# A change to a kernel

A Trainium2 kernel in raw Bass. Each change is traced through the code before it is run; then its result is given, and at the end why.

## The inputs

From the reference program:

~~~python
D_MODEL = 1024
BATCH = 1
SEQ = 512
DEPTH = 1
CHUNK = 64
D_MIX = D_MODEL
HGRN_WIDTH = D_MIX // 2
HGRN_EXPAND = 128
HGRN_HEADS = HGRN_WIDTH // HGRN_EXPAND
HGRN_DK = HGRN_EXPAND
HGRN_DV = HGRN_WIDTH // HGRN_HEADS
ATTN_WIDTH = D_MIX - HGRN_WIDTH
ATTN_HEAD_DIM = 64
ATTN_HEADS = ATTN_WIDTH // ATTN_HEAD_DIM
LEFT_CHUNKS = 8
BAND = (LEFT_CHUNKS + 1) * CHUNK
MAX_REL = 128
N_REL = 2 * MAX_REL + 1
N_GROUPS = 4
EXPERTS_PER_GROUP = 8
N_EXPERTS = N_GROUPS * EXPERTS_PER_GROUP
EXPERT_FF = D_MODEL // 4
TOP_K = 2
EPS = 1e-6
IN_SPLITS = [HGRN_WIDTH, 2 * HGRN_WIDTH, 3 * HGRN_WIDTH, 4 * HGRN_WIDTH,
             4 * HGRN_WIDTH + ATTN_WIDTH, 4 * HGRN_WIDTH + 2 * ATTN_WIDTH]
IN_COLS = 4 * HGRN_WIDTH + 3 * ATTN_WIDTH
kernel_name = "hymba_style_hgrn2_band_attn_hier_moe"
_drawn_inputs = setup_inputs
def setup_inputs(seed: int = 0) -> dict:
    key = jax.random.key(seed)
    ks = jax.random.split(key, 16)
    f32 = jnp.float32
    nrm = lambda k, shape, s: jax.random.normal(k, shape, f32) * s
    return {
        "x": nrm(ks[0], (BATCH, SEQ, D_MODEL), 1.0),
        "norm_mix_w": 1.0 + nrm(ks[1], (DEPTH, D_MODEL), 0.02),
        "w_in": nrm(ks[2], (DEPTH, D_MODEL, IN_COLS), D_MODEL ** -0.5),
        "hgrn_lower_bounds": nrm(ks[3], (DEPTH, HGRN_WIDTH), 0.5),
        "hgrn_gnorm_w": 1.0 + nrm(ks[4], (DEPTH, HGRN_WIDTH), 0.02),
        "attn_rel_bias": nrm(ks[5], (DEPTH, ATTN_HEADS, N_REL), 0.1),
        "attn_norm_w": 1.0 + nrm(ks[6], (DEPTH, ATTN_WIDTH), 0.02),
        "w_out": nrm(ks[7], (DEPTH, D_MIX, D_MODEL), D_MIX ** -0.5),
        "norm_ffn_w": 1.0 + nrm(ks[8], (DEPTH, D_MODEL), 0.02),
        "moe_w_group": nrm(ks[9], (DEPTH, D_MODEL, N_GROUPS), D_MODEL ** -0.5),
        "moe_w_expert": nrm(ks[10], (DEPTH, D_MODEL, N_EXPERTS), D_MODEL ** -0.5),
        "moe_w1": nrm(ks[11], (DEPTH, N_EXPERTS, D_MODEL, EXPERT_FF), D_MODEL ** -0.5),
        "moe_w3": nrm(ks[12], (DEPTH, N_EXPERTS, D_MODEL, EXPERT_FF), D_MODEL ** -0.5),
        "moe_w2": nrm(ks[13], (DEPTH, N_EXPERTS, EXPERT_FF, D_MODEL), EXPERT_FF ** -0.5),
        "final_norm_w": 1.0 + nrm(ks[14], (D_MODEL,), 0.02),
    }
def setup_inputs(seed=0):
    import zlib
    import numpy as np
    out = dict(_drawn_inputs(seed))
    spreads = {}
    factors = {'hgrn_gnorm_w': 9.393, 'final_norm_w': 8.257, 'attn_norm_w': 5.348, 'norm_ffn_w': 3.992}
    for name, (base, spread) in spreads.items():
        noise = np.random.default_rng([zlib.crc32(name.encode()), seed]).standard_normal(out[name].shape)
        drawn = base * np.exp(spread * noise) if base else spread * noise
        out[name] = __import__('jax').numpy.asarray(drawn.astype(out[name].dtype))
    for name, factor in factors.items():
        out[name] = (out[name] * factor).astype(out[name].dtype)
    return out
~~~

## The kernel

This version passes the check below. Parts that the changes do not touch are left out, as marked.

~~~python
from contextlib import ExitStack
import numpy as np
import concourse.bass as bass
from concourse import mybir
ALU = mybir.AluOpType
ACT = mybir.ActivationFunctionType
AX_X = mybir.AxisListType.X
F32 = mybir.dt.float32
I32 = mybir.dt.int32
U32 = mybir.dt.uint32
P = 128
T = 512
D = 1024
NT = T // P
KD = D // P
HW_ = 512
RH = 4
AH, AD = 8, 64
NREL = 257
# ... lines 20 to 32 stand in the diff
ARENA = 52800
GROUPS = ["f", "q", "v", "ak", "aq", "av", "g"]
GROUP_COL = {"q": 0, "f": 512, "v": 1024, "g": 1536, "aq": 2048, "ak": 2560, "av": 3072}
# ... lines 36 to 42 left out
        for half in range(2):
# ... lines 44 to 72 left out
        kind, i = step[0], step[1]
# ... lines 74 to 94 left out
def steps_after_recurrence():
# ... lines 96 to 107 left out
    for i in range(NT):
        at = 8 * i + 10
# ... lines 110 to 114 left out
        after = outs + 8
# ... lines 116 to 133 left out
def trunk(nc, x, w_in, w_out, rel_ext, vecs, w_route, norm_ffn, norm_final, w1, w3, w2, consts, out):
    ctx = ExitStack()
    with ctx:
        def sem(name):
            return ctx.enter_context(nc.semaphore(name))
        arena = ctx.enter_context(nc.sbuf_tensor("arena", [P, ARENA], F32))
        idx = ctx.enter_context(nc.sbuf_tensor("idx", [P, NCH], U32))
        pos_u = ctx.enter_context(nc.sbuf_tensor("pos_u", [P, NCH], U32))
        top_idx = ctx.enter_context(nc.sbuf_tensor("top_idx", [P, 16], U32))
        ctl = ctx.enter_context(nc.sbuf_tensor("ctl", [1, NE * (3 + MORE)], I32))
        PS = [ctx.enter_context(nc.psum_tensor(f"bank{b}", [P, 512], F32)) for b in range(8)]
        def part(at, size):
            return arena[:, at:at + size]
        xs = part(0, 4096).rearrange("p (i d) -> p i d", i=NT)
# ... lines 148 to 154 stand in the diff
        xn = [part(R + 2048, 1024), part(R + 3072, 1024)]
        kdT = part(R, 1536).rearrange("p (c n) -> p c n", c=3)
# ... lines 157 to 161 left out
        Q, K, S = 30720, 32768, 34816
# ... lines 163 to 166 left out
        Sasm = part(S, 2048).rearrange("p (b t) -> p b t", t=P)
        mixT = [part(K + 1024 * b, 1024).rearrange("p (k t) -> p k t", k=KD) for b in range(2)]
        h2T = [part(S + 1024 * b, 1024).rearrange("p (k t) -> p k t", k=KD) for b in range(2)]
        acc = part(36864, 512)
        V_, AQ, AK, AV = 37376, 39424, 41472, 43520
        vtok = part(V_, 2048).rearrange("p (c n) -> p c n", c=NT)
        h2tok = [part(V_, 1024), part(V_ + 1024, 1024)]
# ... lines 174 to 191 stand in the diff
        sm = 49664 + C_END + V_END + KD * 36 + 4
        small_at = [sm]
        def small(n):
            at = small_at[0]
            small_at[0] += n
            assert small_at[0] <= ARENA
            return part(at, n)
        ident, upper, ones_, iota = (cst[:, c:c + P] for c in (C_ID, C_UP, C_ONE, C_IOTA))
# ... lines 200 to 202 left out
        ebl = small(16)
        oss, ors = small(16), small(16)
        mx, rden = small(8), small(8)
        nmx, den, ams, ars = ([small(8) for b in range(2)] for n in range(4))
# ... lines 207 to 214 stand in the diff
        lg, gpad, gm8, goh, em, em8 = part(RW, 36), part(RW + 36, 8), part(RW + 44, 8), part(RW + 52, 4), part(RW + 56, 32), part(RW + 88, 8)
# ... lines 216 to 231 stand in the diff
        taken = [sem(f"bank_taken{b}") for b in range(8)]
        act_step, dve_step, pool_step = sem("act_step"), sem("dve_step"), sem("pool_step")
        x_sq, xn_done = sem("x_squares"), sem("xn_done")
        zprep_a, zprep_v = sem("gate_terms_act"), sem("gate_terms_dve")
        lv_sub, lv_exp, lv_mul = sem("level_diff"), sem("level_exp"), sem("level_operands")
        sasm_done = sem("scores_placed")
        o_sq, o_root, o_kept = sem("o_squares"), sem("o_root"), sem("o_kept")
        pr_max, pr_exp, pt_pe = sem("row_max"), sem("probs_exp"), sem("probs_transposed")
        at_ms, at_root, at_done = sem("att_squares"), sem("att_root"), sem("att_done")
# ... lines 241 to 252 stand in the diff
        def bank(name):
            return PS[PLAN[name][0]]
# ... lines 255 to 261 left out
        def wait_filled(eng, *name):
            b, n = PLAN[name]
            eng.wait_ge(filled[b], n + 1)
            return PS[b]
        def take(ins, *name):
            ins.then_inc(taken[PLAN[name][0]], 1)
        def wait_taken(eng, *name):
            b, n = PLAN[name]
            eng.wait_ge(taken[b], n + 1)
# ... lines 271 to 277 left out
        def expert_views(s):
            w = wslot[s]
            w13 = w[:, 0:2 * W13].rearrange("p (m k f) -> p m k f", m=2, k=KD)
# ... lines 281 to 286 stand in the diff
            chain(eng.tensor_scalar(u, in_, 1.0 / n, EPS, ALU.mult, ALU.add))
            chain(eng.tensor_scalar(y.bitcast(I32), u.bitcast(I32), -0.5, float(0x5F3759DF), ALU.mult, ALU.add))
            for step in range(3):
                chain(eng.tensor_tensor(w, y, y, ALU.mult))
# ... lines 291 to 298 left out
        def _(sp):
            def win(g, n):
                b = GROUP_BUF[g]
                sp.dma_start(ring[b], w_in_d[:, :, GROUP_COL[g]:GROUP_COL[g] + 512]).then_inc(win_in[b], 16)
            sp.dma_start(xs[:, 0, :], x_d[0]).then_inc(x_in[0], 16)
            sp.dma_start(cst, consts).then_inc(cst_in, 16)
            sp.dma_start(vec, vecs).then_inc(cst_in, 16)
            sp.dma_start(wr, w_route).then_inc(cst_in, 16)
            for i in range(1, NT):
# ... lines 308 to 313 stand in the diff
            win("av", 5)
            wait_filled(sp, "v", 3)
            win("g", 6)
            wait_filled(sp, "ak", 3)
            sp.dma_start(wout[0], w_out_d[:, :, 0:512]).then_inc(wout_in[0], 16)
            def expert(s, e, sem_):
                sp.dma_start(wslot[s][:, 0:W13], w1_d[e]).then_inc(sem_, 16)
                sp.dma_start(wslot[s][:, W13:2 * W13], w3_d[e]).then_inc(sem_, 16)
                sp.dma_start(expert_views(s)[1], w2_d[e]).then_inc(sem_, 16)
            wait_filled(sp, "aq", 3)
            bsrc = bass.AP(rel_ext.tensor, 0, [[1, P], [639, AH], [1, 512]])
            sp.dma_start(bias, bsrc).then_inc(bias_in, 16)
            wait_filled(sp, "o", 3)
            sp.dma_start(bc_ffn, norm_ffn.partition_broadcast(P)).then_inc(bc_in, 16)
            wait_filled(sp, "g", 3)
            sp.dma_start(wout[1], w_out_d[:, :, 512:1024]).then_inc(wout_in[1], 16)
            expert(0, 0, w_in_sem[0])
            def store_h2(i):
                sp.wait_ge(h2_done, i + 1)
                sp.dma_start(XN[i * P:(i + 1) * P, :], h2tok[i % 2]).then_inc(h2_out[i % 2], 16)
            store_h2(0)
            store_h2(1)
            sp.wait_ge(at_done, NT)
# ... lines 337 to 354 stand in the diff
            sp.wait_ge(out_sem, 16 * NT)
        @block.gpsimd
        def _(pool):
            pool.memset(acc, 1.0).then_inc(pool_step, 1)
            pool.wait_ge(pool_step, 1)
            pool.memset(acc.rearrange("p (c t) -> p c t", t=P)[:, :, 0:1], 0.0).then_inc(cleared, 1)
            pool.memset(Sasm, 0.0).then_inc(cleared, 1)
            steps = [1]
            def chain(ins):
                ins.then_inc(pool_step, 1)
                steps[0] += 1
                pool.wait_ge(pool_step, steps[0])
            for kind, i, *_ in STEPS:
# ... lines 368 to 373 left out
                if kind == "ffn_in":
                    pool.wait_ge(x2_sq, i + 1)
                    inverse_root(pool, chain, pool_scratch, 16, rstd2[:, i:i + 1], ssq2[:, i:i + 1], D).then_inc(x2_root, 1)
            pool.wait_ge(idx_done, 1)
            for b in range(2):
                pool.wait_ge(h2_out[b], 16 * NT // 2)
            pool.memset(xt[:, :, NA:SL], 0.0).then_inc(pads, 1)
            for c in range(NCH):
                if c >= 4:
# ... lines 383 to 395 stand in the diff
            for i in range(NT):
                pe.wait_ge(xn_done, i + 1)
# ... lines 398 to 422 left out
            def small_blocks(ps, lhs, rhs):
                for hc in range(16):
                    for j in range(4):
                        at = hc * P + 32 * j
# ... lines 427 to 434 left out
            def level(li):
                pe.wait_ge(lv_mul, li + 1)
                buf = L[li % 2]
                if li == 0:
                    for half in range(2):
                        ps = claim(pe, "level", 0, half)
                        for n in range(8):
                            at = (8 * half + n) * P
# ... lines 443 to 445 left out
                elif li == 1:
                    ps = claim(pe, "level", 1, 0)
                    for hc in range(16):
                        for j in range(2):
                            at = hc * P + 64 * j
# ... lines 451 to 481 left out
            def rec_out(c):
# ... lines 483 to 486 left out
                for h in range(RH):
                    last = pe.matmul(ps[:, h * P:(h + 1) * P], Sasm[:, 4 * h + c, :], vtok[:, c, h * P:(h + 1) * P],
                                     start=True, stop=c == 0)
                    if c:
                        at = (4 * h + c) * P
# ... lines 492 to 580 left out
            for c in range(NCH):
                pe.wait_ge(gat[c % 4], 16 * (c // 4 + 1))
                if c >= 2:
                    pe.wait_ge(xt_a, c - 1)
                    pe.wait_ge(xt_v, c - 1)
                for half in range(2):
                    for n in range(4):
# ... lines 588 to 657 stand in the diff
                return act.activation(out_, in_, f, **k)
            steps = [0]
            def chain(ins):
                ins.then_inc(act_step, 1)
                steps[0] += 1
                act.wait_ge(act_step, steps[0])
# ... lines 664 to 746 left out
            for step in STEPS:
# ... lines 748 to 764 left out
                if kind == "ffn_in":
                    wait_taken(act, "out", i, 0)
                    wait_taken(act, "out", i, 1)
                    if i >= 1:
                        act.wait_ge(x2_sq, i)
                    a(part(M + 1024 * i, 1024), xs[:, i, :], ACT.Square, accum_out=ssq2[:, i:i + 1]).then_inc(x2_sq, 1)
# ... lines 771 to 778 left out
                    act.wait_ge(r_exp_in, 2 * i + 2)
                    a(t4[:, 1:2], t4[:, 0:1], ACT.Exp).then_inc(r_exp, 1)
# ... lines 781 to 823 stand in the diff
                    act.wait_ge(f_sq, i)
                a(junk, xs[:, i, :], ACT.Square, accum_out=fssq[:, i:i + 1]).then_inc(f_sq, 1)
        @block.vector
        def _(v):
            steps = [0]
            def chain(ins):
                ins.then_inc(dve_step, 1)
                steps[0] += 1
                v.wait_ge(dve_step, steps[0])
# ... lines 833 to 835 left out
            for i in range(NT):
# ... lines 837 to 840 left out
                v.tensor_scalar(xn[i % 2], xs[:, i, :], rstd[:, i:i + 1], None, ALU.mult).then_inc(xn_done, 1)
# ... lines 842 to 847 left out
            v.tensor_tensor(lbw[:, 0:4], lb_in, lb_in, ALU.subtract).then_inc(zprep_v, 1)
# ... lines 849 to 851 left out
            v.tensor_tensor(lbw[:, 8:12], lbw[:, 8:12], lbw[:, 8:12], ALU.subtract).then_inc(zprep_v, 1)
# ... lines 853 to 858 left out
            v.scalar_tensor_tensor(L[1], L[0], 2.0, bcum, ALU.mult, ALU.add).then_inc(zprep_v, 1)
            v.wait_ge(zprep_a, 4)
            v.tensor_tensor(L[0], L[0], L[1], ALU.add).then_inc(zprep_v, 1)
            v.wait_ge(zprep_v, 4)
            v.tensor_tensor(L[1], bcum, L[0], ALU.add).then_inc(zprep_v, 1)
# ... lines 864 to 867 left out
            v.wait_ge(cleared, 1)
# ... lines 869 to 872 left out
            def diff(li):
# ... lines 874 to 878 left out
                v.tensor_tensor(l4[:, :, 1, :], b4[:, :, 1, :], mid, ALU.subtract).then_inc(lv_sub, 1)
            def operands(li):
# ... lines 881 to 884 left out
                v.tensor_tensor(l4[:, :, 1, :], l4[:, :, 1, :], q4[:, :, 1, :], ALU.mult).then_inc(lv_mul, 1)
            def masked(ps, m):
                w = cst[:, C_MASK + 32 * m:C_MASK + 32 * m + 32].unsqueeze(1).to_broadcast([P, 16, 32])
                return ps[:].rearrange("p (b t) -> p b t", t=32), w
            acc3 = acc.rearrange("p (b t) -> p b t", t=32)
# ... lines 890 to 895 stand in the diff
                                           ps[0:64, :].rearrange("p (b t) -> p b t", t=64)), "level", 0, half)
                elif li == 1:
                    ps = wait_filled(v, "level", 1, 0)
                    v.tensor_copy(Sasm[0:32, :, 32:64], ps[0:32, :].rearrange("p (b t) -> p b t", t=32))
# ... lines 900 to 907 left out
            v.wait_ge(cleared, 2)
# ... lines 909 to 922 left out
            v.tensor_tensor(L[1], L[1], qT, ALU.mult).then_inc(lv_mul, 1)
            wait_filled(v, "level", 6, 0)
            last_b = bv[:, :, P - 1:P].to_broadcast([P, 16, P])
            v.tensor_tensor(L[0].rearrange("p (n t) -> p n t", t=P), last_b, bv, ALU.subtract).then_inc(lv_sub, 1)
# ... lines 927 to 931 left out
            v.tensor_tensor(L[0], L[0], kT, ALU.mult).then_inc(lv_mul, 1)
            v.wait_ge(lv_mul, 9)
            for c in range(3):
# ... lines 935 to 937 left out
                else:
                    for h in range(RH):
                        ins = v.scalar_tensor_tensor(states[:, c, h * P:(h + 1) * P], states[:, c - 1, h * P:(h + 1) * P],
# ... lines 941 to 943 left out
            for c in range(NT):
# ... lines 945 to 947 left out
                v.sem_inc(o_kept, 1)
# ... lines 949 to 952 left out
            for step in STEPS:
                kind, i = step[0], step[1]
                if kind == "score":
# ... lines 956 to 964 left out
                    v.tensor_scalar(nmx[i % 2][:, h:h + 1], mx[:, h:h + 1], -1.0, None, ALU.mult).then_inc(pr_max, 1)
                if kind == "att_norm":
# ... lines 967 to 974 left out
                    v.tensor_reduce(ams[i % 2], att_sq.rearrange("p (h d) -> p h d", h=AH), AX_X, ALU.add).then_inc(at_ms, 1)
                if kind == "att_scale":
                    v.wait_ge(at_root, i + 1)
                    o3 = mixed[:, i, 512:1024].rearrange("p (h d) -> p h d", h=AH)
                    v.tensor_tensor(o3, o3, ars[i % 2].unsqueeze(2).to_broadcast([P, AH, AD]), ALU.mult).then_inc(at_done, 1)
# ... lines 980 to 997 left out
                if kind == "h2":
# ... lines 999 to 1004 left out
                    turn = "p (d k) -> p k d"
                    v.scalar_tensor_tensor(h2tok[i % 2].rearrange("p (k d) -> p k d", k=KD), xs[:, i, :].rearrange(turn, k=KD),
                                           rstd2[:, i:i + 1], bc_ffn.rearrange(turn, k=KD), ALU.mult, ALU.mult).then_inc(h2_done, 1)
# ... lines 1008 to 1010 left out
                if kind == "route":
# ... lines 1012 to 1022 left out
                    v.tensor_scalar(gex, lg[:, 0:NG], gm8[:, 0:1], None, ALU.subtract).then_inc(r_exp_in, 1)
# ... lines 1024 to 1027 left out
                    v.tensor_tensor(t4[:, 0:1], em8[:, 1:2], em8[:, 0:1], ALU.subtract).then_inc(r_exp_in, 1)
# ... lines 1029 to 1032 left out
                    v.tensor_tensor(A[:, i, :], A12[:, 0:32], A12[:, 32:64], ALU.add).then_inc(assign_done, 1)
                    v.wait_ge(r_exp, 2 * i + 2)
                    chain(v.tensor_scalar(t4[:, 2:3], t4[:, 1:2], 1.0, None, ALU.add))
                    chain(v.tensor_tensor(t4[:, 2:3], t4[:, 2:3], gsum, ALU.mult))
                    chain(v.reciprocal(gate[:, i, 0:1], t4[:, 2:3]))
# ... lines 1038 to 1044 stand in the diff
                    chain(v.tensor_copy(cnt, ps[:, NT * NE:(NT + 1) * NE]))
# ... lines 1046 to 1053 stand in the diff
                    chain(v.tensor_tensor(over, pos.unsqueeze(2).to_broadcast([P, NCH, 8]),
                                          edges.unsqueeze(1).to_broadcast([P, NCH, 8]), ALU.is_ge))
                    chain(v.tensor_reduce(chunk, over, AX_X, ALU.add))
                    chain(v.scalar_tensor_tensor(within, chunk, -float(P), pos, ALU.mult, ALU.add))
                    chain(v.tensor_tensor(onehot_c, iota[:, 0:NCH].unsqueeze(1).to_broadcast([P, NCH, NCH]),
                                          chunk.unsqueeze(2).to_broadcast([P, NCH, NCH]), ALU.is_equal))
                    chain(v.tensor_tensor(onehot_c, onehot_c, cst[:, C_TOK:C_TOK + NCH].unsqueeze(2).to_broadcast([P, NCH, NCH]), ALU.mult))
                    v.tensor_tensor(onehot_p, iota.unsqueeze(1).to_broadcast([P, NCH, P]),
                                    within.unsqueeze(2).to_broadcast([P, NCH, P]), ALU.is_equal).then_inc(oh_done, 1)
# ... lines 1063 to 1129 stand in the diff
                    v.wait_ge(bc2_in, 16)
                chain(v.scalar_tensor_tensor(xs[:, i, :], yin[2 * i], gate[:, i, 0:1], xs[:, i, :], ALU.mult, ALU.add))
                v.scalar_tensor_tensor(xs[:, i, :], yin[2 * i + 1], gate[:, i, 1:2], xs[:, i, :], ALU.mult, ALU.add).then_inc(f_sum, 1)
                v.wait_ge(f_sq, i + 1)
                root(frstd[:, i:i + 1], fssq[:, i:i + 1], D)
                v.scalar_tensor_tensor(xs[:, i, :], xs[:, i, :], frstd[:, i:i + 1], bc_fin, ALU.mult, ALU.mult).then_inc(f_done, 1)
# ... lines 1136 to 1176 left out
~~~

## The check

Each version is built for the chip and then run in the instruction-level simulator with its race detector on. The run must end, and the outputs must be finite and agree with the reference within bounds. A version can fail by a data race, a semaphore race, a deadlock, NaN or inf, wrong values, a read of memory that it has not written, or a refusal by the build. The simulator fills memory that was never written with NaN and refuses most reads of bytes that still belong to an earlier tile.

## Change 1, to the kernel above

~~~diff
--- before.py
+++ after.py
@@ -20,13 +20,15 @@
 NG, NE, EPG, FF = 4, 32, 8, 256
 NA = 2 * T
 NCH = NA // P
-WIN = 96
+WIN = 64
 MORE = (T - 1) // WIN
+EXTRA = NA // WIN
 SL = NA + WIN
 EPS = 1e-6
 NEG = -1e30
 HALVES = [64, 32, 16, 8, 4, 2, 1]
 WSLOTS = 4
+PEEL, BODY = 4, 4
 W13, W2, WE = KD * FF, 2 * D, 2 * KD * FF + 2 * D
 C_ID, C_UP, C_ONE, C_IOTA, C_MASK, C_TOK, C_END = 0, 128, 256, 384, 512, 704, 712
 V_MIX, V_LB, V_OUT, V_END = 0, 8, 12, 20
@@ -148,7 +150,7 @@
         ring = [part(4096 + 4096 * b, 4096).rearrange("p (k n) -> p k n", k=KD) for b in range(4)]
         hT = part(20480, 4096).rearrange("p (k t) -> p k t", k=KD)
         wout = [ring[3], part(20480, 4096).rearrange("p (k n) -> p k n", k=KD)]
-        wslot = [part(24576, WE), part(4096 + WE, WE), part(4096, WE), part(4096 + 2 * WE, WE)]
+        wslot = [part(24576, WE), part(4096 + WE, WE), part(4096, WE), part(39424, WE)]
         R = 24576
         bcum = part(R, 2048)
         L = [part(R + 2048, 2048), part(R + 4096, 2048)]
@@ -174,18 +176,19 @@
         aqT = part(AQ, 2048).rearrange("p (b t) -> p b t", b=4)
         akT = part(AK, 2048).rearrange("p (b t) -> p b t", b=4)
         avt = part(AV, 2048).rearrange("p (c n) -> p c n", c=NT)
-        XT_, YT_ = 30720, 30720 + KD * SL
+        XT_ = 30720
         xt = part(XT_, KD * SL).rearrange("p (k t) -> p k t", k=KD)
-        yt = part(YT_, KD * SL).rearrange("p (k t) -> p k t", k=KD)
-        xg = [part(YT_ + 1024 * b, 1024) for b in range(4)]
-        SC = YT_ + 4096
-        onehot_p = part(SC, 1024).rearrange("p (a t) -> p a t", a=NCH)
         M = 45568
         mixed = part(M, 4096).rearrange("p (i n) -> p i n", i=NT)
-        bc_fin = part(YT_ + KD * SL, 1024)
-        yrow = [part(XT_ + 1024 * b, 1024) for b in range(4)]
+        xg = [part(M + 1024 * b, 1024) for b in range(4)]
+        SC = M + 1024
+        onehot_p = part(SC, 1024).rearrange("p (a t) -> p a t", a=NCH)
+        xwin = [part(M + 512 * b, 512).rearrange("p (k t) -> p k t", k=KD) for b in range(3)]
+        y_rows = [part(M + 512 * (3 + b), 512) for b in range(3)]
+        gu = [part(M + 512 * 6 + 256 * b, 256) for b in range(3)]
+        bc_fin = part(XT_ + 1024, 1024)
         yin = [part(4096 + 1024 * n, 1024) for n in range(2 * NT)]
-        junk = part(XT_ + 4096, 1024)
+        junk = part(XT_, 1024)
         cst = part(49664, C_END)
         vec = part(49664 + C_END, V_END)
         wr = part(49664 + C_END + V_END, KD * 36).rearrange("p (k n) -> p k n", k=KD)
@@ -207,8 +210,8 @@
         ssq2, rstd2 = small(NT), small(NT)
         gate = small(8).rearrange("p (i k) -> p i k", k=2)
         expid = small(8)
-        sil = [small(2 * WIN) for b in range(3)]
-        hid = [small(2 * WIN) for b in range(3)]
+        sil = [small(2 * WIN).rearrange("p (j t) -> p j t", j=2) for b in range(3)]
+        hid = [small(2 * WIN).rearrange("p (j t) -> p j t", j=2) for b in range(3)]
         fssq, frstd = small(NT), small(NT)
         root_scratch, pool_scratch = small(12), small(48)
         RW = 36864
@@ -216,16 +219,19 @@
         gex, gsum, t4 = part(RW + 96, 4), part(RW + 100, 1), part(RW + 104, 8)
         A12 = part(RW + 112, 64)
         A = part(RW + 176, 128).rearrange("p (i e) -> p i e", i=NT)
-        S0 = SC + 1024
-        hot = part(S0, 256).rearrange("p (i k e) -> p i k e", i=NT, k=2)
-        hotw = part(S0 + 256, 256).rearrange("p (i k e) -> p i k e", i=NT, k=2)
-        cnt, incl, off = part(S0 + 512, 32), part(S0 + 544, 32), part(S0 + 576, 32)
-        pos, chunk, within = part(S0 + 608, 8), part(S0 + 616, 8), part(S0 + 624, 8)
-        edges = part(S0 + 632, 8)
-        over = part(S0 + 640, 64).rearrange("p (a n) -> p a n", a=NCH)
-        onehot_c = part(S0 + 704, 64).rearrange("p (a n) -> p a n", a=NCH)
+        S0 = 22528
+        hot, hotw, hot1 = (part(S0 + 256 * n, 256).rearrange("p (i k e) -> p i k e", i=NT, k=2) for n in range(3))
+        cnt, incl, off = (part(S0 + 768 + 32 * n, 32) for n in range(3))
+        pos, chunk, within, edges, rank, row, late, wl = (part(S0 + 864 + 8 * n, 8) for n in range(8))
+        wl = wl[:, 0:MORE]
+        over = part(S0 + 928, 64).rearrange("p (a n) -> p a n", a=NCH)
+        onehot_c = part(S0 + 992, 64).rearrange("p (a n) -> p a n", a=NCH)
+        tbl = part(S0 + 1056, NE * (3 + MORE))
+        tw = part(S0 + 1056 + NE * (3 + MORE), NE * MORE).rearrange("p (e w) -> p e w", w=MORE)
+        rest = part(S0 + 1056 + NE * (3 + 2 * MORE), NE)
+        assert S0 + 1056 + NE * (4 + 2 * MORE) <= 24576
         XN = nc.dram_tensor("h2_rows", [T, D], F32, kind="Internal").ap()
-        Y = nc.dram_tensor("expert_rows", [NA, D], F32, kind="Internal").ap()
+        Y = nc.dram_tensor("expert_rows", [(NE + EXTRA) * WIN, D], F32, kind="Internal").ap()
         x_in, cst_in, win_in = [sem(f"x_in{i}") for i in range(NT)], sem("cst_in"), [sem(f"win_in{b}") for b in range(4)]
         wout_in, bias_in, bc_in = [sem("wout_in0"), sem("wout_in1")], sem("bias_in"), sem("bc_in")
         filled = [sem(f"bank_filled{b}") for b in range(8)]
@@ -241,12 +247,16 @@
         x2_sq, x2_root = sem("x2_squares"), sem("x2_root")
         h2_done, h2_out = sem("h2_done"), [sem("h2_stored0"), sem("h2_stored1")]
         r_exp_in, r_exp, assign_done = sem("router_exp_in"), sem("router_exp"), sem("assign_done")
+        rows_done = sem("output_rows_known")
         oh_done, idx_done, ctl_done = sem("onehots_done"), sem("idx_done"), sem("windows_done")
         w_in_sem = [sem(f"expert_weights_in{s}") for s in range(WSLOTS)]
         gat, xg_turned, xt_a, xt_v, pads = [sem(f"rows_gathered{b}") for b in range(4)], sem("rows_transposed"), sem("xt_copied_act"), sem("xt_copied_dve"), sem("pads_cleared")
-        m_h, m_sil, m_hid, m_y, m_yc_a, m_yc_v = sem("up_products"), sem("silu_done"), sem("hidden_done"), sem("down_products"), sem("y_copied_act"), sem("y_copied_dve")
-        e_h, e_sil, e_hid, e_y, e_yc_a, e_yc_v = sem("more_up_products"), sem("more_silu_done"), sem("more_hidden_done"), sem("more_down_products"), sem("more_y_copied_act"), sem("more_y_copied_dve")
-        y_turned, y_row_a, y_row_v, y_out = sem("y_transposed"), sem("y_rows_copied_act"), sem("y_rows_copied_dve"), [sem(f"y_rows_stored{b}") for b in range(4)]
+        m_w, m_h, m_gu, m_t, m_sil, m_hid, m_y, m_yc = (sem(n) for n in (
+            "window_copied", "up_products", "gate_up_copied", "gate_up_transposed", "silu_done", "hidden_done", "down_products", "y_copied"))
+        e_w, e_h, e_gu, e_t, e_sil, e_hid, e_y, e_yc, e_out = (sem(n) for n in (
+            "more_window_copied", "more_up_products", "more_gate_up_copied", "more_gate_up_transposed", "more_silu_done",
+            "more_hidden_done", "more_down_products", "more_y_copied", "more_y_stored"))
+        y_out, y_clear = [sem(f"y_stored{b}") for b in range(2)], sem("spare_rows_cleared")
         f_in = [sem(f"token_rows_in{i}") for i in range(NT)]
         f_sum, f_sq, f_done, out_sem = sem("final_sum"), sem("final_squares"), sem("final_rows"), sem("out_stored")
         bc2_in, cleared = sem("final_norm_in"), sem("cleared")
@@ -281,6 +291,20 @@
             return w13, w[:, 2 * W13:WE].rearrange("p (j n) -> p j n", j=2)
         def first_of(eng, e):
             return eng.value_load(ctl[0:1, bass.ds(e, 1)], min_val=0, max_val=NA)
+        def at(r, j, n=BODY):
+            return j if r is None else r * n + j
+        def all_experts(eng, one):
+            for j in range(PEEL):
+                one(None, j)
+            with eng.Fori(0, (NE - PEEL) // BODY) as r:
+                for j in range(PEEL, PEEL + BODY):
+                    one(r, j)
+        def further_windows(eng, e, window):
+            count = eng.value_load(ctl[0:1, bass.ds(e + NE, 1)], min_val=0, max_val=MORE)
+            with eng.If(count > 0):
+                before = eng.value_load(ctl[0:1, bass.ds(e + 2 * NE, 1)], min_val=0, max_val=EXTRA)
+                with eng.Fori(0, count) as w:
+                    window(before, w, e)
         def inverse_root(eng, chain, scratch, width, out_, in_, n):
             m = out_.shape[-1]
             u, y, w = (scratch[:, width * b:width * b + m] for b in range(3))
@@ -308,6 +332,10 @@
                 sp.dma_start(xs[:, i, :], x_d[i]).then_inc(x_in[i], 16)
             for n in range(4):
                 win(GROUPS[n], n)
+            sp.wait_ge(cleared, 2)
+            for n in range(EXTRA * WIN // (2 * P)):
+                first = NE * WIN + n * 2 * P
+                sp.dma_start(Y[first:first + 2 * P].rearrange("(p r) d -> p (r d)", r=2), Sasm.rearrange("p b t -> p (b t)")).then_inc(y_clear, 16)
             wait_filled(sp, "f", 3)
             win("aq", 4)
             wait_filled(sp, "q", 3)
@@ -337,18 +365,26 @@
             expert(1, 1, w_in_sem[1])
             store_h2(2)
             expert(2, 2, w_in_sem[2])
+            expert(3, 3, w_in_sem[3])
             store_h2(3)
-            sp.wait_ge(x2_sq, NT)
+            def store_y(r, j):
+                sp.wait_ge(m_yc, at(r, j + 1))
+                for half in range(2):
+                    sp.dma_start(Y[bass.ds(at(r, WIN * j, WIN * BODY), WIN), half * 512:(half + 1) * 512],
+                                 y_rows[j % 2][half * WIN:(half + 1) * WIN, :]).then_inc(y_out[j % 2], 16)
+            def reload(r, j):
+                sp.wait_ge(m_y, at(r, j + 1))
+                expert(j % WSLOTS, at(r, j + WSLOTS), w_in_sem[j % WSLOTS])
+            for j in range(PEEL):
+                reload(None, j)
+                store_y(None, j)
+            with sp.Fori(0, (NE - PEEL) // BODY - 1) as r:
+                for j in range(PEEL, PEEL + BODY):
+                    reload(r, j)
+                    store_y(r, j)
+            for j in range(NE - BODY, NE):
+                store_y(None, j)
             sp.dma_start(bc_fin, norm_final.partition_broadcast(P)).then_inc(bc2_in, 16)
-            expert(3, 3, w_in_sem[3])
-            with sp.Fori(0, NE // WSLOTS - 1) as r:
-                for s in range(WSLOTS):
-                    sp.wait_ge(m_y, r * WSLOTS + s + 1)
-                    expert(s, r * WSLOTS + (WSLOTS + s), w_in_sem[s])
-            for c in range(NCH):
-                sp.wait_ge(y_row_a, c + 1)
-                sp.wait_ge(y_row_v, c + 1)
-                sp.dma_start(Y[c * P:(c + 1) * P, :], yrow[c % 4]).then_inc(y_out[c % 4], 16)
             for i in range(NT):
                 sp.wait_ge(f_done, i + 1)
                 sp.dma_start(out_d[i], xs[:, i, :]).then_inc(out_sem, 16)
@@ -383,13 +419,14 @@
                     pool.wait_ge(xg_turned, c - 3)
                 pool.indirect_dma_start(xg[c % 4], None, XN, bass.IndirectOffsetOnAxis(ap=idx[:, c:c + 1], axis=0),
                                         bounds_check=T - 1).then_inc(gat[c % 4], 16)
-            for b in range(4):
-                pool.wait_ge(y_out[b], 16 * NCH // 4)
+            pool.wait_ge(rows_done, 1)
+            for b in range(2):
+                pool.wait_ge(y_out[b], 16 * NE)
             for i in range(NT):
                 for k in range(2):
                     n = 2 * i + k
                     pool.indirect_dma_start(yin[n], None, Y, bass.IndirectOffsetOnAxis(ap=pos_u[:, n:n + 1], axis=0),
-                                            bounds_check=NA - 1).then_inc(f_in[i], 16)
+                                            bounds_check=(NE + EXTRA) * WIN - 1).then_inc(f_in[i], 16)
         @block.tensor
         def _(pe):
             pe.wait_ge(cst_in, 48)
@@ -588,70 +625,51 @@
                         k = 4 * half + n
                         last = pe.transpose(PS[4 * (c % 2) + half][:, n * P:(n + 1) * P], xg[c % 4][:, k * P:(k + 1) * P], ident)
                 last.then_inc(xg_turned, 1)
-            def up(ps, s, first, done):
+            def up(ps, s, xw, done):
                 w13, _ = expert_views(s)
-                for m in range(2):
-                    for j in range(2):
-                        for k in range(KD):
-                            at = (2 * m + j) * WIN
-                            last = pe.matmul(ps[:, at:at + WIN], w13[:, m, k, j * P:(j + 1) * P], xt[:, k, bass.ds(first, WIN)],
-                                             start=k == 0, stop=k == KD - 1)
+                for k in range(KD):
+                    for m in range(2):
+                        last = pe.matmul(ps[m * WIN:(m + 1) * WIN, 0:FF], xw[:, k, :], w13[:, m, k, :], start=k == 0, stop=k == KD - 1)
                 last.then_inc(done, 1)
-            def down(b0, h, s, done):
+            def turn(ps, g, done):
+                for j in range(2):
+                    last = pe.transpose(ps[:, j * P:(j + 1) * P], g[:, j * P:(j + 1) * P], ident)
+                last.then_inc(done, 1)
+            def down(ps, h, s, done):
                 _, w2v = expert_views(s)
-                for c in range(KD):
-                    for j in range(2):
-                        last = pe.matmul(PS[b0 + c // 4][:, (c % 4) * WIN:(c % 4 + 1) * WIN], w2v[:, j, c * P:(c + 1) * P],
-                                         h[:, j * WIN:(j + 1) * WIN], start=j == 0, stop=j == 1)
+                for j in range(2):
+                    for half in range(2):
+                        last = pe.matmul(ps[half * WIN:(half + 1) * WIN, :], h[:, j, :], w2v[:, j, half * 512:(half + 1) * 512],
+                                         start=j == 0, stop=j == 1)
                 last.then_inc(done, 1)
-            def more(e, s):
-                count = pe.value_load(ctl[0:1, bass.ds(e + NE, 1)], min_val=0, max_val=MORE)
-                with pe.If(count > 0):
-                    before = pe.value_load(ctl[0:1, bass.ds(e + 2 * NE, 1)], min_val=0, max_val=NCH + 3)
-                    with pe.Fori(0, count) as w:
-                        first = pe.value_load(ctl[0:1, bass.ds(e * MORE + w + 3 * NE, 1)], min_val=0, max_val=NA)
-                        up(PS[4], s, first, e_h)
-                        pe.wait_ge(e_hid, before + w + 1)
-                        down(5, hid[2], s, e_y)
-                        pe.wait_ge(e_yc_a, before + w + 1)
-                        pe.wait_ge(e_yc_v, before + w + 1)
-            pe.wait_ge(xt_a, NCH)
-            pe.wait_ge(xt_v, NCH)
-            pe.wait_ge(pads, 1)
+            def previous_down(r, j):
+                pe.wait_ge(m_hid, at(r, j))
+                if j >= 3:
+                    pe.wait_ge(m_yc, at(r, j - 2))
+                down(PS[4 + (j - 1) % 2], hid[(j - 1) % 2], (j - 1) % WSLOTS, m_y)
+            def one(r, j):
+                s = j % WSLOTS
+                pe.wait_ge(w_in_sem[s], at(r, 48 * (j // WSLOTS + 1), 48 * BODY // WSLOTS))
+                def window(before, w, e):
+                    pe.wait_ge(e_w, before + w + 1)
+                    up(PS[6], s, xwin[2], e_h)
+                    pe.wait_ge(e_gu, before + w + 1)
+                    turn(PS[7], gu[2], e_t)
+                    pe.wait_ge(e_hid, before + w + 1)
+                    down(PS[6], hid[2], s, e_y)
+                    pe.wait_ge(e_yc, before + w + 1)
+                further_windows(pe, at(r, j), window)
+                pe.wait_ge(m_w, at(r, j + 1))
+                if j >= 2:
+                    pe.wait_ge(m_gu, at(r, j - 1))
+                up(PS[j % 2], s, xwin[j % 2], m_h)
+                if j >= 1:
+                    previous_down(r, j)
+                pe.wait_ge(m_gu, at(r, j + 1))
+                turn(PS[2 + j % 2], gu[j % 2], m_t)
             pe.wait_ge(ctl_done, 1)
-            for e in range(WSLOTS):
-                pe.wait_ge(w_in_sem[e], 48)
-                more(e, e)
-                up(PS[e % 2], e, first_of(pe, e), m_h)
-                if e >= 1:
-                    pe.wait_ge(m_hid, e)
-                    if e >= 2:
-                        pe.wait_ge(m_yc_a, e - 1)
-                        pe.wait_ge(m_yc_v, e - 1)
-                    down(2, hid[(e - 1) % 2], e - 1, m_y)
-            with pe.Fori(1, NE // WSLOTS) as r:
-                for s in range(WSLOTS):
-                    pe.wait_ge(w_in_sem[s], r * 48 + 48)
-                    more(r * WSLOTS + s, s)
-                    up(PS[s % 2], s, first_of(pe, r * WSLOTS + s), m_h)
-                    pe.wait_ge(m_hid, r * WSLOTS + s)
-                    pe.wait_ge(m_yc_a, r * WSLOTS + (s - 1))
-                    pe.wait_ge(m_yc_v, r * WSLOTS + (s - 1))
-                    down(2, hid[(s - 1) % 2], (s - 1) % WSLOTS, m_y)
-            pe.wait_ge(m_hid, NE)
-            pe.wait_ge(m_yc_a, NE - 1)
-            pe.wait_ge(m_yc_v, NE - 1)
-            down(2, hid[1], WSLOTS - 1, m_y)
-            pe.wait_ge(m_yc_a, NE)
-            pe.wait_ge(m_yc_v, NE)
-            for c in range(NCH):
-                if c >= 2:
-                    pe.wait_ge(y_row_a, c - 1)
-                    pe.wait_ge(y_row_v, c - 1)
-                for half in range(2):
-                    for n in range(4):
-                        last = pe.transpose(PS[4 * (c % 2) + half][:, n * P:(n + 1) * P], yt[:, 4 * half + n, c * P:(c + 1) * P], ident)
-                last.then_inc(y_turned, 1)
+            all_experts(pe, one)
+            previous_down(None, NE)
         @block.scalar
         def _(act):
             def a(out_, in_, f, **k):
@@ -781,43 +799,42 @@
             for c in range(NCH):
                 act.wait_ge(xg_turned, c + 1)
                 a(xt[:, 4:8, c * P:(c + 1) * P], PS[4 * (c % 2) + 1][:].rearrange("p (k t) -> p k t", k=4), ACT.Copy).then_inc(xt_a, 1)
-            def y_copy(b0, first, done):
-                a(yt[:, 0:4, bass.ds(first, WIN)], PS[b0][:, 0:4 * WIN].rearrange("p (k t) -> p k t", k=4), ACT.Copy).then_inc(done, 1)
-            def more(e):
-                count = act.value_load(ctl[0:1, bass.ds(e + NE, 1)], min_val=0, max_val=MORE)
-                with act.If(count > 0):
-                    before = act.value_load(ctl[0:1, bass.ds(e + 2 * NE, 1)], min_val=0, max_val=NCH + 3)
-                    with act.Fori(0, count) as w:
-                        act.wait_ge(e_h, before + w + 1)
-                        a(sil[2], PS[4][:, 0:2 * WIN], ACT.Silu).then_inc(e_sil, 1)
-                        first = act.value_load(ctl[0:1, bass.ds(e * MORE + w + 3 * NE, 1)], min_val=0, max_val=NA)
-                        act.wait_ge(e_y, before + w + 1)
-                        y_copy(5, first, e_yc_a)
+            def keep_y(r, j):
+                act.wait_ge(m_y, at(r, j + 1))
+                if j >= 2:
+                    act.wait_ge(y_out[j % 2], at(r, 32 * (j // 2), 16 * BODY))
+                a(y_rows[j % 2], PS[4 + j % 2][:], ACT.Copy).then_inc(m_yc, 1)
+            def one(r, j):
+                def window(before, w, e):
+                    act.wait_ge(e_h, before + w + 1)
+                    a(gu[2], PS[6][:, 0:FF], ACT.Copy).then_inc(e_gu, 1)
+                    act.wait_ge(e_t, before + w + 1)
+                    a(sil[2], PS[7][:, 0:2 * P].rearrange("p (j m t) -> p j m t", j=2, m=2)[:, :, 0, :], ACT.Silu).then_inc(e_sil, 1)
+                    act.wait_ge(e_y, before + w + 1)
+                    a(y_rows[2], PS[6][:], ACT.Copy).then_inc(e_yc, 1)
+                    act.wait_ge(e_yc, before + w + 1)
+                    row = nc.s_assert_within((before + w) * WIN + NE * WIN, NE * WIN, (NE + EXTRA - 1) * WIN,
+                                             skip_runtime_bounds_check_because="1024 assignments make fewer than 16 further windows")
+                    for half in range(2):
+                        act.dma_start(Y[bass.ds(row, WIN), half * 512:(half + 1) * 512],
+                                      y_rows[2][half * WIN:(half + 1) * WIN, :]).then_inc(e_out, 16)
+                    act.wait_ge(e_out, (before + w) * 32 + 32)
+                further_windows(act, at(r, j), window)
+                act.wait_ge(m_h, at(r, j + 1))
+                if j >= 2:
+                    act.wait_ge(m_t, at(r, j - 1))
+                a(gu[j % 2], PS[j % 2][:, 0:FF], ACT.Copy).then_inc(m_gu, 1)
+                if j >= 1:
+                    keep_y(r, j - 1)
+                act.wait_ge(m_t, at(r, j + 1))
+                if j >= 2:
+                    act.wait_ge(m_hid, at(r, j - 1))
+                a(sil[j % 2], PS[2 + j % 2][:, 0:2 * P].rearrange("p (j m t) -> p j m t", j=2, m=2)[:, :, 0, :],
+                  ACT.Silu).then_inc(m_sil, 1)
+            act.wait_ge(y_clear, 16 * EXTRA * WIN // (2 * P))
             act.wait_ge(ctl_done, 1)
-            for e in range(WSLOTS):
-                more(e)
-                act.wait_ge(m_h, e + 1)
-                a(sil[e % 2], PS[e % 2][:, 0:2 * WIN], ACT.Silu).then_inc(m_sil, 1)
-                if e >= 1:
-                    first = first_of(act, e - 1)
-                    act.wait_ge(m_y, e)
-                    y_copy(2, first, m_yc_a)
-            with act.Fori(1, NE // WSLOTS) as r:
-                for s in range(WSLOTS):
-                    more(r * WSLOTS + s)
-                    act.wait_ge(m_h, r * WSLOTS + s + 1)
-                    a(sil[s % 2], PS[s % 2][:, 0:2 * WIN], ACT.Silu).then_inc(m_sil, 1)
-                    first = first_of(act, r * WSLOTS + (s - 1))
-                    act.wait_ge(m_y, r * WSLOTS + s)
-                    y_copy(2, first, m_yc_a)
-            first = first_of(act, NE - 1)
-            act.wait_ge(m_y, NE)
-            y_copy(2, first, m_yc_a)
-            for c in range(NCH):
-                act.wait_ge(y_turned, c + 1)
-                if c >= 4:
-                    act.wait_ge(y_out[c % 4], 16)
-                a(yrow[c % 4][:, 512:1024], PS[4 * (c % 2) + 1][:], ACT.Copy).then_inc(y_row_a, 1)
+            all_experts(act, one)
+            keep_y(None, NE - 1)
             for i in range(NT):
                 act.wait_ge(f_sum, i + 1)
                 if i:
@@ -890,6 +907,7 @@
             tmp3 = part(M, 512).rearrange("p (b t) -> p b t", t=32)
             def place(li):
                 if li == 0:
+                    v.wait_ge(y_clear, 16 * EXTRA * WIN // (2 * P))
                     for half in range(2):
                         ps = wait_filled(v, "level", 0, half)
                         take(v.tensor_copy(Sasm[0:64, 8 * half:8 * half + 8, 64:128],
@@ -1038,7 +1056,7 @@
                     chain(v.tensor_tensor(gate[:, i, 1:2], gate[:, i, 0:1], t4[:, 1:2], ALU.mult))
                 if kind == "sort":
                     i8 = iota[:, 0:NE].unsqueeze(1).unsqueeze(1).to_broadcast([P, NT, 2, NE])
-                    chain(v.tensor_tensor(hot, i8, expid.rearrange("p (i k) -> p i k", k=2).unsqueeze(3).to_broadcast([P, NT, 2, NE]),
+                    chain(v.tensor_tensor(hot1, i8, expid.rearrange("p (i k) -> p i k", k=2).unsqueeze(3).to_broadcast([P, NT, 2, NE]),
                                           ALU.is_equal))
                     chain(v.tensor_scalar(edges, iota[:, 1:9], float(P), None, ALU.mult))
                     ps = wait_filled(v, "rank")
@@ -1046,8 +1064,8 @@
                     chain(v.tensor_tensor_scan(incl, ones_[:, 0:NE], cnt, 0.0, ALU.mult, ALU.add))
                     chain(v.tensor_tensor(off, incl, cnt, ALU.subtract))
                     rank4 = ps[:, 0:NT * NE].rearrange("p (i e) -> p i e", i=NT).unsqueeze(2).to_broadcast([P, NT, 2, NE])
-                    take(v.tensor_tensor(hotw, hot, rank4, ALU.mult), "rank")
-                    chain(v.tensor_tensor(hot, hot, off.unsqueeze(1).unsqueeze(1).to_broadcast([P, NT, 2, NE]), ALU.mult))
+                    take(v.tensor_tensor(hotw, hot1, rank4, ALU.mult), "rank")
+                    chain(v.tensor_tensor(hot, hot1, off.unsqueeze(1).unsqueeze(1).to_broadcast([P, NT, 2, NE]), ALU.mult))
                     wait_taken(v, "rank")
                     chain(v.tensor_tensor(hotw, hotw, hot, ALU.add))
                     chain(v.tensor_reduce(pos, hotw.rearrange("p i k e -> p (i k) e"), AX_X, ALU.add))
@@ -1063,67 +1081,61 @@
                     ps = wait_filled(v, "list")
                     take(v.tensor_copy(idx[:], ps[:, 0:NCH]), "list")
                     wait_taken(v, "list")
-                    v.tensor_copy(pos_u[:], pos).then_inc(idx_done, 1)
-                    n1, o1 = cnt[0:1], off[0:1]
-                    W0 = SC
-                    tbl = part(W0, NE * (3 + MORE))[0:1]
-                    tw = part(W0 + NE * (3 + MORE), NE * MORE)[0:1].rearrange("p (e w) -> p e w", w=MORE)
-                    wl = part(W0 + NE * (3 + 2 * MORE), MORE)[0:1]
-                    rest = part(W0 + NE * (3 + 2 * MORE) + 8, NE)[0:1]
-                    chain(v.tensor_copy(tbl[:, 0:NE], o1))
-                    chain(v.tensor_scalar(wl, iota[0:1, 1:1 + MORE], float(WIN), None, ALU.mult))
-                    wlb = wl.unsqueeze(1).to_broadcast([1, NE, MORE])
-                    chain(v.tensor_tensor(tw, n1.unsqueeze(2).to_broadcast([1, NE, MORE]), wlb, ALU.is_gt))
+                    v.sem_inc(idx_done, 1)
+                    chain(v.tensor_copy(tbl[:, 0:NE], off))
+                    chain(v.tensor_scalar(wl, iota[:, 1:1 + MORE], float(WIN), None, ALU.mult))
+                    wlb = wl.unsqueeze(1).to_broadcast([P, NE, MORE])
+                    chain(v.tensor_tensor(tw, cnt.unsqueeze(2).to_broadcast([P, NE, MORE]), wlb, ALU.is_gt))
                     chain(v.tensor_reduce(tbl[:, NE:2 * NE], tw, AX_X, ALU.add))
-                    chain(v.tensor_tensor_scan(rest, ones_[0:1, 0:NE], tbl[:, NE:2 * NE], 0.0, ALU.mult, ALU.add))
+                    chain(v.tensor_tensor_scan(rest, ones_[:, 0:NE], tbl[:, NE:2 * NE], 0.0, ALU.mult, ALU.add))
                     chain(v.tensor_tensor(tbl[:, 2 * NE:3 * NE], rest, tbl[:, NE:2 * NE], ALU.subtract))
-                    chain(v.tensor_scalar(rest, n1, -float(WIN), None, ALU.add))
-                    st = tbl[:, 3 * NE:].rearrange("p (e w) -> p e w", w=MORE)
-                    chain(v.tensor_tensor(tw, rest.unsqueeze(2).to_broadcast([1, NE, MORE]), wlb, ALU.min))
-                    chain(v.tensor_tensor(st, tw, o1.unsqueeze(2).to_broadcast([1, NE, MORE]), ALU.add))
-                    v.tensor_copy(ctl[:], tbl).then_inc(ctl_done, 1)
+                    chain(v.tensor_tensor(tbl[:, 3 * NE:].rearrange("p (e w) -> p e w", w=MORE), wlb,
+                                          off.unsqueeze(2).to_broadcast([P, NE, MORE]), ALU.add))
+                    v.tensor_copy(ctl[:], tbl[0:1]).then_inc(ctl_done, 1)
+                    chain(v.tensor_tensor(hotw, hot1, off.unsqueeze(1).unsqueeze(1).to_broadcast([P, NT, 2, NE]), ALU.mult))
+                    chain(v.tensor_reduce(rank, hotw.rearrange("p i k e -> p (i k) e"), AX_X, ALU.add))
+                    chain(v.tensor_tensor(rank, pos, rank, ALU.subtract))
+                    chain(v.tensor_tensor(hotw, hot1, tbl[:, 2 * NE:3 * NE].unsqueeze(1).unsqueeze(1).to_broadcast([P, NT, 2, NE]), ALU.mult))
+                    chain(v.tensor_reduce(row, hotw.rearrange("p i k e -> p (i k) e"), AX_X, ALU.add))
+                    chain(v.tensor_scalar(row, row, float(NE - 1), None, ALU.add))
+                    chain(v.tensor_tensor(row, row, expid, ALU.subtract))
+                    chain(v.tensor_scalar(late, rank, float(WIN), None, ALU.is_ge))
+                    chain(v.tensor_tensor(row, row, late, ALU.mult))
+                    chain(v.tensor_tensor(row, row, expid, ALU.add))
+                    chain(v.scalar_tensor_tensor(row, row, float(WIN), rank, ALU.mult, ALU.add))
+                    v.tensor_copy(pos_u[:], row).then_inc(rows_done, 1)
             for c in range(NCH):
                 v.wait_ge(xg_turned, c + 1)
                 v.tensor_copy(xt[:, 0:4, c * P:(c + 1) * P], PS[4 * (c % 2)][:].rearrange("p (k t) -> p k t", k=4)).then_inc(xt_v, 1)
             def hidden(ps, b, done):
-                v.tensor_tensor(hid[b], sil[b], ps[:, 2 * WIN:4 * WIN], ALU.mult).then_inc(done, 1)
-            def y_copy(b0, first, done):
-                v.tensor_copy(yt[:, 4:8, bass.ds(first, WIN)], PS[b0 + 1][:, 0:4 * WIN].rearrange("p (k t) -> p k t", k=4)).then_inc(done, 1)
-            def more(e):
-                count = v.value_load(ctl[0:1, bass.ds(e + NE, 1)], min_val=0, max_val=MORE)
-                with v.If(count > 0):
-                    before = v.value_load(ctl[0:1, bass.ds(e + 2 * NE, 1)], min_val=0, max_val=NCH + 3)
-                    with v.Fori(0, count) as w:
-                        v.wait_ge(e_sil, before + w + 1)
-                        hidden(PS[4], 2, e_hid)
-                        first = v.value_load(ctl[0:1, bass.ds(e * MORE + w + 3 * NE, 1)], min_val=0, max_val=NA)
-                        v.wait_ge(e_y, before + w + 1)
-                        y_copy(5, first, e_yc_v)
+                v.tensor_tensor(hid[b], sil[b], ps[:, 0:2 * P].rearrange("p (j m t) -> p j m t", j=2, m=2)[:, :, 1, :],
+                                ALU.mult).then_inc(done, 1)
+            def copy_window(b, first, done):
+                v.tensor_copy(xwin[b], xt[:, :, bass.ds(first, WIN)]).then_inc(done, 1)
+            def previous_hidden(r, j):
+                v.wait_ge(m_sil, at(r, j))
+                if j >= 3:
+                    v.wait_ge(m_y, at(r, j - 2))
+                hidden(PS[2 + (j - 1) % 2], (j - 1) % 2, m_hid)
+            def one(r, j):
+                def window(before, w, e):
+                    copy_window(2, v.value_load(ctl[0:1, bass.ds(e * MORE + w + 3 * NE, 1)], min_val=0, max_val=NA), e_w)
+                    v.wait_ge(e_sil, before + w + 1)
+                    hidden(PS[7], 2, e_hid)
+                further_windows(v, at(r, j), window)
+                first = first_of(v, at(r, j))
+                if j >= 2:
+                    v.wait_ge(m_h, at(r, j - 1))
+                copy_window(j % 2, first, m_w)
+                if j >= 1:
+                    previous_hidden(r, j)
+            for c in range(NCH):
+                v.wait_ge(xt_v, c + 1)
+            v.wait_ge(xt_a, NCH)
+            v.wait_ge(pads, 1)
             v.wait_ge(ctl_done, 1)
-            for e in range(WSLOTS):
-                more(e)
-                v.wait_ge(m_sil, e + 1)
-                hidden(PS[e % 2], e % 2, m_hid)
-                if e >= 1:
-                    first = first_of(v, e - 1)
-                    v.wait_ge(m_y, e)
-                    y_copy(2, first, m_yc_v)
-            with v.Fori(1, NE // WSLOTS) as r:
-                for s in range(WSLOTS):
-                    more(r * WSLOTS + s)
-                    v.wait_ge(m_sil, r * WSLOTS + s + 1)
-                    hidden(PS[s % 2], s % 2, m_hid)
-                    first = first_of(v, r * WSLOTS + (s - 1))
-                    v.wait_ge(m_y, r * WSLOTS + s)
-                    y_copy(2, first, m_yc_v)
-            first = first_of(v, NE - 1)
-            v.wait_ge(m_y, NE)
-            y_copy(2, first, m_yc_v)
-            for c in range(NCH):
-                v.wait_ge(y_turned, c + 1)
-                if c >= 4:
-                    v.wait_ge(y_out[c % 4], 16)
-                v.tensor_copy(yrow[c % 4][:, 0:512], PS[4 * (c % 2)][:]).then_inc(y_row_v, 1)
+            all_experts(v, one)
+            previous_hidden(None, NE)
             for i in range(NT):
                 v.wait_ge(f_in[i], 32)
                 if i == 0:
~~~

### Trace

1. The hunks, in order.
 - Constants: `WIN` 64, so `MORE` = 511//64 = 7, `SL` = 1088, `EXTRA` = 16; `PEEL`, `BODY` = 4.
 - Layout: `wslot[3]`, `xt`, `xg`, `onehot_p`, `xwin`, `y_rows`, `gu`, `bc_fin`, `junk`; `sil`/`hid` as `[P,2,64]`; sort scratch at `S0` = 22528; `Y` grows to 3072 rows.
 - Semaphores: `m_*`, `e_*`, `y_out` (2), `y_clear`, `rows_done`; helpers `at`, `all_experts`, `further_windows`.
 - SP: four zero stores into `Y`, `expert(3, 3)` earlier, `store_y`/`reload` loops, `bc_fin` later.
 - Pool: waits and bound of the last gathers.
 - PE, ACT, DVE: a new expert pipeline on banks 0-5, further windows on 6-7; `place(0)` waits `y_clear`; the sort computes `row`.

2. Space. `WE` = 2*2048 + 2048 = 6144. Slots: 24576..30720, 10240..16384, 4096..10240, 39424..45568. `xt` is 30720 + 8*1088 = 39424, meeting slot 3 exactly. `S0`: 22528+1056 = 23584, `tbl` 320 to 23904, `tw` 224 to 24128, `rest` 32 to 24160, below 24576. In M: `xwin` to 47104, `y_rows` to 48640, `gu` to 49408, below 49664. `sil` and `hid` shrink, so the `small` area shrinks. No new overlap among simultaneous buffers.

3. Do the reused bytes still have readers? Slot 3 covers AQ, AK and AV; `expert(3, 3)` follows `sp.wait_ge(at_done, NT)`, after the last attention output. `S0` lies in `wout[1]`; `hot1` is written in the sort, after DVE's routing of all tiles, hence after the output products. `onehot_p` at M+1024 overlaps ACT's square scratch for i=1; Pool waits `x2_sq` before `x2_root`, which feeds `h2`; the printed lines omit DVE's wait, but `rstd2` is read there. `xg[1]` overlaps `onehot_p`: `sem_inc(idx_done, 1)` comes after `wait_taken(v, "list")`, when PE's list product is finished and `idx` copied. A bare increment is not a completion signal by itself, as the Trainium skill's PSUM page warns, but the wait just before it supplies completion. Closed.

4. Zero stores. SP waits `cleared` >= 2, which needs both Pool memsets. Four DMAs of 256 rows, each 128 x 2048 from `Sasm`: 1024 rows, semaphore 64. `place(0)` waits 16*1024//256 = 64 before writing `Sasm`, and ACT waits 64 before any further-window store. Nothing Pool does before `cleared` needs SP, so no cycle. Whether hidden lines write `Sasm` before level 0 is not shown; level 0 is the first level placed.

5. Sort. `cnt`, `off` and `hot1` are full-partition. With e's further windows counted in `tbl[NE:2NE]`, `before` is the exclusive scan. For rank < 64, `late`=0 and row = 64e + rank. For rank 130, the value is (before+31-e+e)*64+130 = (32+before+1)*64+2: further window w=1, position 2. That matches the ACT store row (before+w)*64 + 2048. Starts are off + 64(w+1), matching `wlb + off`. Is `hot` still one-hot when needed? `hot1` is not overwritten; `hot` holds the product. `take`'s write to `hotw` is awaited by `wait_taken`. Further windows total below 1024/64 = 16, so row stays within (47)*64. Starts above NA sit in unused table entries only.

6. PE products. `up` writes `ps[0:64,0:256]` and `ps[64:128,0:256]` interleaved over k. Does the second `start` clear the first group? The Trainium skill's PSUM page puts the zero region at bank × written quadrants; 0-1 and 2-3 are disjoint. `down` uses the same halves with 512 columns, one bank. The turned bank, viewed `(j m t)`, gives gate at m=0 and up at m=1; `hid[:, j, :]` is `[128,64]`, matching `w2v[:, j]`. Shapes agree.

7. Pipeline, j=0,1,2. DVE copies `xwin[0]` after `xt_v`, `xt_a` and `pads`; `m_w`=1. PE `up` bank 0, ACT copies `gu[0]`, PE turns into bank 2, ACT Silu gives `m_sil`=1. At j=1 DVE copies `xwin[1]` before `previous_hidden` (`m_sil`>=1), PE runs `up` on bank 1, waits `m_hid`>=1, then down(0) on bank 4; ACT copies `gu[1]`, then `keep_y(0)` on `m_y`>=1. j=2: bank 0 waits `m_gu`>=1, `xwin[0]` waits `m_h`>=1, `gu[0]` waits `m_t`>=1, `sil[0]` waits `m_hid`>=1. Each guards the j-2 user. Bank 2 reuse by `turn` is covered by `previous_down`'s `m_hid`>=2. At j=3, down(2) on bank 4 waits `m_yc`>=1 and `hid[0]` waits `m_y`>=1: right.

8. Can it hang? At iteration j each engine needs only results of j-1 or earlier steps of j: `m_hid`>=j needs Silu(j-1), which needs turn(j-1), at the end of PE's previous trip. Middle trip r=1, j=7 is expert 11: PE weight wait 96+48 = 144 for slot 3, third load, right. Last trip r=6, j=7 is 31; tails use 32 and 31. Loads: SP's body runs six trips, last index 5*4+7+4 = 31. Stores: 4+24+4 = 32.

9. Output buffers. `keep_y(None,2)` waits `y_out[0]`>=32, both halves of store 0. r=1, j=8-1=7 passed as `keep_y(1,6)`: expert 10, 32*3+64 = 160 = five earlier stores on buffer 0, right. Only one store pair per semaphore is in flight, so increments cannot mix. Pool waits 512 = 16 stores of 32 on each. ACT's own `e_out` wait precedes later `m_yc`, so Pool is ordered after further windows too. The gathers into 4096..12288 follow every down product through `m_yc`.

10. Further windows. DVE `xwin[2]`, PE bank 6, ACT `gu[2]`, bank 7, Silu, hidden, down on bank 6 after `e_gu`, copy, store. DVE may copy the next window after `e_hid`; the earlier `up` finished before `e_sil`. The next `up` waits `e_w` and PE already waited `e_yc`. ACT cannot refill `y_rows[2]` before `e_out` reaches its full multiple of 32. All three engines take windows of j before their main step j, in agreement.

11. Startup reuse of banks 0,1,4,5 from row transposes: `m_w` comes after DVE's `xt_v` and `xt_a` waits, which cover both readers. `xwin` and `gu` over `xg` follow all eight `xg_turned`. `bc_fin` over `xt` follows SP's wait of `m_yc` = 32, hence every window copy. `pads` is now awaited by DVE alone, the sole `xt` reader; `xt` stripes at 1024..1088 are finite.

12. Is a row read unwritten? First windows fill 2048 rows whole and zeros fill the other 1024. New operands are legal: PSUM reached only by PE, ACT and DVE, DMAs from SBUF, dynamic offsets through loaded registers. `at` as a helper name is shadowed only inside nested functions where printed; hidden engine-level lines remain unseen.

13. No fault emerges. The riskiest access is the reuse of `xg`/`onehot_p` bytes in M by windows and rows, closed by `v.wait_ge(xg_turned, c + 1)` and `wait_taken(v, "list")`. The forecast is a pass, with residual doubt in hidden lines.

Verdict before the run: it passes the check (chance of passing: 82 in 100).

### Result

The version passed the check.

## Why change 1 passed

A near version failed with a data race:

~~~text
RaceCondition: Single-core race (core 0)
WRITE(arena) without proper synchronization with prior op READ(arena) that updates y_stored1 to 144, but this WRITE only waited on y_stored1 >= 128. The prior op is SDMA packets on HWDGE queue of SP (qSPDynamicHW) engines 0,1,2,3,4,5,6,7,8,9,10,11,12,13,14,15 (#85 on engine 0).
Prior Instruction I-311 :  SP DMACopy out=[dt.float32@expert_rows_set:R[SP_tmp_309][[1024, 64], [1, 512]], R64[SP_bcreg1_lo:SP_bcreg1_hi]] in=[dt.float32@arena_set+47616:[[52800, 64], [1, 512]], R64[SP_bcreg1_lo:SP_bcreg1_hi]] queue=qSPDynamicHW mode=Copy oob_is_err=True cce_op=AluOpType.bypass single_packet=False ant_dge_precooked=False  update:S[y_stored1]+=16
[cut]
~~~

From that version to this one (the hunks that bear on the fault; 9 others are left out):

~~~diff
--- before.py
+++ after.py
@@ -23,11 +23,11 @@
 WIN = 64
 MORE = (T - 1) // WIN
-EXTRA = (NA - 1) // WIN
+EXTRA = NA // WIN
 SL = NA + WIN
 EPS = 1e-6
 NEG = -1e30
 HALVES = [64, 32, 16, 8, 4, 2, 1]
-WSLOTS = 5
-PEEL, BODY = 2, 10
+WSLOTS = 4
+PEEL, BODY = 4, 4
 W13, W2, WE = KD * FF, 2 * D, 2 * KD * FF + 2 * D
 C_ID, C_UP, C_ONE, C_IOTA, C_MASK, C_TOK, C_END = 0, 128, 256, 384, 512, 704, 712
~~~

The place most likely to break is reuse of `y_rows[1]` across loop trips. `keep_y` waits on `y_out[j % 2]` only under `if j >= 2:`, and that test uses the unrolled `j`, not the expert number `at(r, j)`. With `PEEL, BODY = 4, 4` the loop calls `keep_y(r, j - 1)` with 3 to 6, so the wait is always emitted; `keep_y(1, 3)`, expert 7, waits 32 + 64 = 96, which is the three stores of experts 1, 3 and 5.

The near version had `PEEL, BODY = 2, 10`. Its loop starts at j = 2 and calls `keep_y(r, 1)`, which emits no `y_out` wait on any trip. At r = 1 that is expert 11. Its predecessor on the buffer, expert 9, waited 32*4 = 128, and the first half of store 9 raises the semaphore to 144: the message's two numbers. Its source, arena+47616, is 45568 + 2048, `y_rows[1]`. The writer's line is cut; it is likely ACT's copy in `keep_y`.

The rule comes from the code and the message: a guard on `j` may drop a wait that later trips rely on only in peeled trips. The `if j >= 3:` guards in `previous_down` and `previous_hidden` would also drop waits at j = 2; the message shows no such pair.

On a chip. No chip run of this version is shown, and a pass in the simulator leaves that open.

The trace in hindsight. The forecast was right. Step 9 decides: its 160 for `keep_y(1,6)` equals the five stores of experts 0, 2, 4, 6 and 8. It tried the last `j` of a body, though, where the first is the exposed one: `keep_y(r, 3)` against `if j >= 2:`. Step 7 ran the guards in peeled trips only, so the relation of `PEEL` to the guards was never stated. Step 3 leaned on an omitted DVE wait, and step 4 on unseen writers of `Sasm`; the pass settles both for the simulator only.

To carry over. When a software pipeline is split into peeled trips and a runtime loop, check every Python guard such as `if j >= 2:` at the loop body's smallest `j`, including calls made with `j - 1`: a wait dropped there is dropped on every trip.
